# A change to a kernel

A Trainium2 kernel in Tile. Each change is traced through the code before it is run; then its result is given, and at the end why.

## The reference

~~~python
import math
import jax, jax.numpy as jnp
from jax import lax
import numpy as np
D_MODEL = 1024
BATCH = 1
SEQ = 512
DEPTH = 2
HEAD_DIM = 64
A_GROUPS = ((128, 1), (512, 4), (2048, 16))
A_HEADS_PER_GROUP = 4
A_HEADS = A_HEADS_PER_GROUP * len(A_GROUPS)
A_WIDTH = A_HEADS * HEAD_DIM
B_HEADS = D_MODEL // HEAD_DIM
B_WIDTH = B_HEADS * HEAD_DIM
N_A = DEPTH // 2
N_B = DEPTH - N_A
D_FF = 2816
CONV_W = 3
ROPE_DIM = HEAD_DIM // 4
ROPE_THETA = 500000.0
BLK = 128
EPS = 1e-6
NEG = -1e30
kernel_name = "yoco_dilated_fox_convffn_trunk"
def rms_norm(x, g):
    x32 = x.astype(jnp.float32)
    y = x32 * lax.rsqrt(jnp.mean(x32 * x32, axis=-1, keepdims=True) + EPS)
    return (y * g.astype(jnp.float32)).astype(x.dtype)
def rope_tables(T):
    pos = jnp.arange(T, dtype=jnp.float32)
    inv = ROPE_THETA ** (-jnp.arange(0, ROPE_DIM, 2, dtype=jnp.float32) / ROPE_DIM)
    ang = pos[:, None] * inv[None, :]
    return jnp.cos(ang), jnp.sin(ang)
def apply_rope(t, cos, sin):
    half = ROPE_DIM // 2
    c = cos[None, :, None, :].astype(t.dtype)
    s = sin[None, :, None, :].astype(t.dtype)
    x1 = t[..., :half]
    x2 = t[..., half:ROPE_DIM]
    return jnp.concatenate([x1 * c - x2 * s, x2 * c + x1 * s, t[..., ROPE_DIM:]], axis=-1)
def banded_attention(q, k, v, n_back):
    N, L, H, D = q.shape
    nb = L // BLK
    qb = q.reshape(N, nb, BLK, H, D)
    kb = k.reshape(N, nb, BLK, H, D)
    vb = v.reshape(N, nb, BLK, H, D)
    def with_prev(t):
        prev = jnp.pad(t[:, :-1], ((0, 0), (1, 0), (0, 0), (0, 0), (0, 0)))
        return jnp.concatenate([prev, t], axis=2)
    kc, vc = with_prev(kb), with_prev(vb)
    s = jnp.einsum('nbqhd,nbkhd->nbhqk', qb, kc).astype(jnp.float32) * (D ** -0.5)
    rel = (jnp.arange(BLK)[:, None] + BLK) - jnp.arange(2 * BLK)[None, :]
    band = (rel >= 0) & (rel <= n_back)
    has_prev = (jnp.arange(nb)[:, None, None] > 0) | (jnp.arange(2 * BLK)[None, None, :] >= BLK)
    mask = band[None] & has_prev
    s = jnp.where(mask[None, :, None], s, NEG)
    m = jnp.max(s, axis=-1, keepdims=True)
    p = jnp.exp(s - m)
    l = jnp.sum(p, axis=-1, keepdims=True)
    o = jnp.einsum('nbhqk,nbkhd->nbqhd', (p / l).astype(v.dtype), vc)
    lse = (m + jnp.log(l))[..., 0]
    return o.reshape(N, L, H, D), lse.transpose(0, 1, 3, 2).reshape(N, L, H)
def dilated_mixer(xn, w_qkv, w_o, cos, sin):
    B, T, _ = xn.shape
    qkv = xn @ w_qkv
    q, k, v = jnp.split(qkv, 3, axis=-1)
    q = apply_rope(q.reshape(B, T, A_HEADS, HEAD_DIM), cos, sin)
    k = apply_rope(k.reshape(B, T, A_HEADS, HEAD_DIM), cos, sin)
    v = v.reshape(B, T, A_HEADS, HEAD_DIM)
    G = A_HEADS_PER_GROUP
    outs, lses = [], []
    for g, (window, r) in enumerate(A_GROUPS):
        L = T // r
        Lp = -(-L // BLK) * BLK
        def gather(t):
            t = t[:, :, g * G:(g + 1) * G].reshape(B, L, r, G, HEAD_DIM)
            t = t.transpose(0, 2, 1, 3, 4).reshape(B * r, L, G, HEAD_DIM)
            return jnp.pad(t, ((0, 0), (0, Lp - L), (0, 0), (0, 0)))
        o, lse = banded_attention(gather(q), gather(k), gather(v), window // r)
        o = o[:, :L].reshape(B, r, L, G, HEAD_DIM).transpose(0, 2, 1, 3, 4).reshape(B, T, G, HEAD_DIM)
        lse = lse[:, :L].reshape(B, r, L, G).transpose(0, 2, 1, 3).reshape(B, T, G)
        outs.append(o)
        lses.append(lse)
    alpha = jax.nn.softmax(jnp.stack(lses, axis=0), axis=0)
    o = jnp.concatenate([outs[g] * alpha[g][..., None].astype(outs[g].dtype)
                         for g in range(len(A_GROUPS))], axis=2)
    return o.reshape(B, T, A_WIDTH) @ w_o
def fox_mixer(xn, w_q, w_o, k, v, c):
    B, T, _ = xn.shape
    q = (xn @ w_q).reshape(B, T, B_HEADS, HEAD_DIM)
    c_t = c.transpose(0, 2, 1)
    scale = HEAD_DIM ** -0.5
    outs = []
    for i in range(T // BLK):
        q0, q1 = i * BLK, (i + 1) * BLK
        s = jnp.einsum('bqhd,bkhd->bhqk', q[:, q0:q1], k[:, :q1]).astype(jnp.float32) * scale
        s = s + (c_t[:, :, q0:q1, None] - c_t[:, :, None, :q1])
        causal = jnp.arange(q0, q1)[:, None] >= jnp.arange(q1)[None, :]
        s = jnp.where(causal, s, NEG)
        p = jax.nn.softmax(s, axis=-1).astype(v.dtype)
        outs.append(jnp.einsum('bhqk,bkhd->bqhd', p, v[:, :q1]))
    o = jnp.concatenate(outs, axis=1)
    return o.reshape(B, T, B_WIDTH) @ w_o
def conv_ffn(xn, w_up, cw, cb, w_down):
    a = xn @ w_up
    T = a.shape[1]
    ap = jnp.pad(a, ((0, 0), (CONV_W - 1, 0), (0, 0)))
    a = sum(ap[:, j:j + T] * cw[j] for j in range(CONV_W)) + cb
    gate, val = jnp.split(a, 2, axis=-1)
    return (jax.nn.gelu(gate, approximate=True) * val) @ w_down
def setup_inputs(seed: int = 0) -> dict:
    key = jax.random.key(seed)
    ks = jax.random.split(key, 14)
    def nrm(k, shape, fan_in):
        return jax.random.normal(k, shape, jnp.float32) * fan_in ** -0.5
    return {
        "x": jax.random.normal(ks[0], (BATCH, SEQ, D_MODEL), jnp.float32),
        "norm_gains": 1.0 + 0.05 * jax.random.normal(ks[1], (DEPTH, 4, D_MODEL), jnp.float32),
        "w_qkv_a": nrm(ks[2], (N_A, D_MODEL, 3 * A_WIDTH), D_MODEL),
        "w_o_a": nrm(ks[3], (N_A, A_WIDTH, D_MODEL), A_WIDTH),
        "w_q_b": nrm(ks[4], (N_B, D_MODEL, B_WIDTH), D_MODEL),
        "w_o_b": nrm(ks[5], (N_B, B_WIDTH, D_MODEL), B_WIDTH),
        "kv_norm": 1.0 + 0.05 * jax.random.normal(ks[6], (D_MODEL,), jnp.float32),
        "w_kvf": nrm(ks[7], (D_MODEL, 2 * B_WIDTH + B_HEADS), D_MODEL),
        "b_f": 3.0 + 0.5 * jax.random.normal(ks[8], (B_HEADS,), jnp.float32),
        "w_up": nrm(ks[9], (DEPTH, D_MODEL, 2 * D_FF), D_MODEL),
        "conv_w": nrm(ks[10], (DEPTH, CONV_W, 2 * D_FF), CONV_W),
        "conv_b": 0.01 * jax.random.normal(ks[11], (DEPTH, 2 * D_FF), jnp.float32),
        "w_down": nrm(ks[12], (DEPTH, D_FF, D_MODEL), D_FF),
    }
def reference(x, norm_gains, w_qkv_a, w_o_a, w_q_b, w_o_b, kv_norm, w_kvf, b_f,
              w_up, conv_w, conv_b, w_down):
    B, T, _ = x.shape
    cos, sin = rope_tables(T)
    h = x
    k_sh = v_sh = c_sh = None
    for l in range(DEPTH):
        g = norm_gains[l]
        if l < N_A:
            mix = dilated_mixer(rms_norm(h, g[0]), w_qkv_a[l], w_o_a[l], cos, sin)
        else:
            if l == N_A:
                kvf = rms_norm(h, kv_norm) @ w_kvf
                k_sh = kvf[..., :B_WIDTH].reshape(B, T, B_HEADS, HEAD_DIM)
                v_sh = kvf[..., B_WIDTH:2 * B_WIDTH].reshape(B, T, B_HEADS, HEAD_DIM)
                log_f = jax.nn.log_sigmoid((kvf[..., 2 * B_WIDTH:] + b_f).astype(jnp.float32))
                c_sh = jnp.cumsum(log_f, axis=1)
            j = l - N_A
            mix = fox_mixer(rms_norm(h, g[0]), w_q_b[j], w_o_b[j], k_sh, v_sh, c_sh)
        h = h + rms_norm(mix, g[1])
        f = conv_ffn(rms_norm(h, g[2]), w_up[l], conv_w[l], conv_b[l], w_down[l])
        h = h + rms_norm(f, g[3])
    return h
_drawn_inputs = setup_inputs
def setup_inputs(seed=0):
    import zlib
    import numpy as np
    out = dict(_drawn_inputs(seed))
    spreads = {}
    factors = {'conv_b': 4.734}
    for name, (base, spread) in spreads.items():
        noise = np.random.default_rng([zlib.crc32(name.encode()), seed]).standard_normal(out[name].shape)
        drawn = base * np.exp(spread * noise) if base else spread * noise
        out[name] = __import__('jax').numpy.asarray(drawn.astype(out[name].dtype))
    for name, factor in factors.items():
        out[name] = (out[name] * factor).astype(out[name].dtype)
    return out
~~~

## The kernel

This version passes the check below. Parts that the changes do not touch are left out, as marked.

~~~python
from contextlib import ExitStack
from itertools import chain
import concourse.bass as bass
import concourse.tile as tile
from concourse import mybir
from concourse.masks import make_identity
from concourse._compat import with_exitstack
F32 = mybir.dt.float32
F32R = mybir.dt.float32r
BF16 = mybir.dt.bfloat16
AF = mybir.ActivationFunctionType
ALU = mybir.AluOpType
D = 1024
T = 512
NB = 4
# ... lines 16 to 23 left out
ND = NF // 2
LAST = 3
class Weights:
    def __init__(self, nc, new_raw, new_pair, pieces):
# ... lines 28 to 31 left out
        self.n_dma = self.n_split = self.n_get = 0
    def load(self, n):
        while self.n_dma < min(n, len(self.pieces)):
            raw = self.new_raw(self.n_dma)
            for dst, src in self.pieces[self.n_dma](raw):
                self.nc.sync.dma_start(dst, src)
            self.raw[self.n_dma] = raw
            self.n_dma += 1
    def high(self, minus=False, copy=None):
        if self.n_split < len(self.pieces):
            self.load(self.n_split + 1 + self.ahead_dma)
            raw, pair = self.raw.pop(self.n_split), self.new_pair()
            if self.n_split in self.keep:
                self.keep[self.n_split] = raw
            scales = self.scales.get(self.n_split)
            if scales is None:
                (copy or self.nc.scalar.copy)(pair[:, 0], raw)
            else:
                for i, g in enumerate(scales):
                    s = slice(i * 1024 // len(scales), (i + 1) * 1024 // len(scales))
                    self.nc.scalar.activation(pair[:, 0, s], raw[:, s], AF.Identity, scale=g)
            self.half_done.append((raw, pair))
            if minus:
                self.minus()
# ... lines 56 to 58 left out
    def low(self):
        if self.half_done:
            raw, pair = self.half_done.pop()
            scales = self.scales.get(self.n_split)
            if scales is None:
                self.nc.vector.tensor_tensor(pair[:, 1], raw, pair[:, 0].bitcast(F32), ALU.subtract)
            else:
                for i, g in enumerate(scales):
                    s = slice(i * 1024 // len(scales), (i + 1) * 1024 // len(scales))
                    self.nc.vector.scalar_tensor_tensor(pair[:, 1, s], raw[:, s], g, pair[:, 0, s].bitcast(F32),
                                                        ALU.mult, ALU.subtract)
            self.ready[self.n_split] = (pair[:, 0], pair[:, 1])
            self.n_split += 1
    def take(self, k):
        self.load(self.n_split + k + self.ahead_dma)
        raws = [self.raw.pop(self.n_split + i) for i in range(k)]
        self.n_split += k
        return raws
    def low_added(self):
        if self.half_done:
            raw, pair = self.half_done.pop()
            self.nc.gpsimd.dma_start(pair[:, 1], raw, accum_op=ALU.add)
            self.ready[self.n_split] = (pair[:, 0], pair[:, 1])
            self.n_split += 1
    def high_added(self):
        self.high(True)
        self.low_added()
    def split(self, n):
        while self.n_split < min(n, len(self.pieces)):
            self.high()
            self.low()
    def get(self):
        self.n_get += 1
        self.split(self.n_get + self.ahead - 1)
        return self.ready.pop(self.n_get - 1)
@with_exitstack
def trunk_kernel(ctx, tc, x, norm_gains, w_qkv_a, w_o_a, w_q_b, w_o_b, kv_norm, w_kvf, b_f,
                 w_up, conv_w, conv_b, w_down, rope, out):
    nc = tc.nc
    act, dve, pool, pe, sp = nc.scalar, nc.vector, nc.gpsimd, nc.tensor, nc.sync
# ... lines 99 to 119 left out
    def add(f):
        pieces.append(f)
    for g in range(3):
        for s in range(4):
            def f(raw, g=g, s=s):
                v = raw.rearrange("p (k t c) -> p k t c", k=2, t=2)
                src = wqkv.rearrange("(k p) (t c) -> p k t c", p=128, c=256)
                return [(v[:, k], src[:, 2 * s + k, g:g + 4:3, :]) for k in range(2)]
# ... lines 128 to 139 left out
    dT = [tc.dram_tile([ND, 128, 2048], F32, name=f"dT{l}") for l in range(2)]
    def add_ffn(l):
# ... lines 142 to 149 left out
        for j in range(ND):
            add(lambda raw, j=j: [(raw[:, 0:512], w_down[l][j * 256:j * 256 + 128, 0:512]),
                                  (raw[:, 512:1024], dT[l][j, :, 0:512])])
            add(lambda raw, j=j: [(raw, dT[l][j, :, 512:1536])])
        add_rows(w_down[l], range(1, NF, 2))
# ... lines 155 to 171 left out
    def new_raw(n):
        if n >= 6:
            return t4([128, 1024], name="wraw")
        if n % 2 == 0:
            early.append(t8([128, 2, 1024], name="wearly"))
        return early[-1][:, n % 2]
    W = Weights(nc, new_raw, lambda: t8([128, 2, 1024], F32R, name="w"), pieces)
    W.keep.update({first_values + i: None for i in range(4)})
    ctx.enter_context(tc.manual_schedule())
    h = cst.tile([128, NB, D], F32, name="h")
    def load_x(i, *blocks):
        s = slice(i * 512, (i + 1) * 512)
        for b in blocks:
            sp.dma_start(h[:, b, s], xv[b * 128:(b + 1) * 128, s])
    def load_gain(src, name):
        t = t4([128, D], name=name)
        sp.dma_start(t, bass.AP(tensor=src.tensor, offset=src.offset, ap=[[0, 128], [1, D]]))
# ... lines 189 to 235 left out
    sp.dma_start(rp, rope)
# ... lines 237 to 241 left out
    def rstd_h(b, between=None):
# ... lines 243 to 247 left out
        if between is not None:
# ... lines 249 to 272 left out
    class Mix:
        def __init__(self, gain):
            self.gain, self.st = gain, {}
        def half(self, b, n, hf, o):
            self.part(b, n, o, H2[hf], n == 1)
# ... lines 278 to 290 left out
        def add(self, b, parts=(slice(0, D),), done=None):
# ... lines 292 to 294 left out
            for s in parts:
                dve.scalar_tensor_tensor(h[:, b, s], m[:, s], r, h[:, b, s], ALU.mult, ALU.add)
                if done is not None:
# ... lines 298 to 302 left out
    def transpose_in(b, xn, xT, between=None):
        pts = []
        for i in range(2):
# ... lines 306 to 308 left out
            pts.append(pt)
        s = slice(b * 128, b * 128 + 128)
        for i, pt in enumerate(pts):
            if i and between is not None:
# ... lines 313 to 315 left out
            dve.tensor_tensor(lo[:, :, s], pt, hi[:, :, s].bitcast(F32), ALU.subtract)
# ... lines 317 to 324 left out
    class Proj:
# ... lines 326 to 332 left out
        def step(self, kc, b, hf):
# ... lines 334 to 336 left out
            if kc == 0:
                self.banks[b, hf] = bank([128, 512], name="acc")
            mm3(self.banks[b, hf], ah[:, s], al[:, s], w[0][:, H2[hf]], w[1][:, H2[hf]], kc == 0, kc == self.KC - 1)
        def both(self, kc, b):
            if (kc, b) not in self.done:
                self.done.add((kc, b))
                for hf in range(2):
                    self.step(kc, b, hf)
        def finish(self, bd, ahead, hook=None, after={}):
            n = self.KC - self.R
            if hook is None:
                for kc in range(n):
                    for b in range(NB):
                        self.both(kc, b)
                    self.w[kc] = None
            else:
                self.weight(n - 1)
                for b in range(NB):
# ... lines 355 to 358 left out
            for b in range(NB):
                for hf in range(2):
                    for i in range(self.R):
                        if b == 0 and hf == 0:
                            W.ahead = ahead + self.R - i
                        self.step(n + i, b, hf)
                    bd.half(b, hf, hf, self.banks[b, hf])
                    if (b, hf) in after:
                        after[b, hf]()
            W.ahead = 4
    class Boundary:
# ... lines 370 to 375 left out
        def half(self, i, n, hf, o):
            b = self.order[i]
            self.mix.half(b, n, hf, o)
# ... lines 379 to 390 left out
        def transpose(self, b):
            if self.xT is None:
                self.xT = new_xT(self.name)
            transpose_in(b, self.xn.pop(b), self.xT)
    class SharedBoundary(Boundary):
# ... lines 396 to 399 left out
        def half(self, i, n, hf, o):
            b = self.order[i]
            self.mix.half(b, n, hf, o)
# ... lines 403 to 414 left out
        def transpose(self, b, later=None):
            if self.xT is None:
                self.xT = new_xT(self.name)
                self.X = [t8([128, 4, T], name=f"xf{i}") for i in range(2)]
                self.nD = tc.dram_tile([NB, 2, 128, T], F32, name="nD")
# ... lines 420 to 422 left out
            for i in range(2):
# ... lines 424 to 428 left out
                pts.append(pt)
                xfs.append(xf)
            for i, xf in enumerate(xfs):
                hi, lo = self.xT[0][i][:, :, s], self.xT[1][i][:, :, s]
                act.copy(hi, xf)
                dve.tensor_tensor(lo, xf, hi.bitcast(F32), ALU.subtract)
            if later is not None:
# ... lines 436 to 443 left out
        def sum(self, name):
            o, a, b = self.parts(name)
            dve.tensor_tensor(o, a, b, ALU.subtract)
# ... lines 447 to 454 left out
        def sum_low(self, name, added):
# ... lines 456 to 459 left out
            else:
                dve.tensor_tensor(lo, o, hi.bitcast(F32), ALU.subtract)
        def load_second(self, kc):
            if kc < KD:
                self.n[kc] = n = t2([128, NB, 128], name="nt")
                s = slice((kc % 4) * 128, (kc % 4) * 128 + 128)
                sp.dma_start(n, self.nD[:, kc // 4, :, s].rearrange("b p t -> p b t"))
        def second(self, xT, kc):
# ... lines 468 to 471 left out
            dve.scalar_tensor_tensor(lo, n, g, hi.bitcast(F32), ALU.mult, ALU.subtract)
    class Final:
# ... lines 474 to 477 left out
        def out(self, b, parts=H2):
            self.mix.add(b, parts, lambda s: sp.dma_start(outv[b * 128:(b + 1) * 128, s], h[:, b, s]))
        def half(self, i, n, hf, o):
            self.mix.half(self.order[i], n, hf, o)
# ... lines 482 to 489 left out
    def first_products(bd, n):
        bd.norm(3)
        outs = [bank([128, T], name="first") for _ in range(n)]
        ws = []
        for i, o in enumerate(outs):
            if i == 1:
                W.ahead -= 1
            ws.append(W.get())
            feat_mm(ws[i], bd.xT, o, LO)
            if i < 2:
                bd.transpose(2 + i)
            if i == 1:
                W.ahead = 2
        for w, o in zip(ws, outs):
            feat_mm(w, bd.xT, o, HI)
        return outs
    def load_conv(l):
        rows = t2([44, 4, 128], name="cv_rows")
        for j in range(3):
            sp.dma_start(rows[:, j, :], conv_w[l, j].rearrange("(c p) -> c p", p=128))
        sp.dma_start(rows[:, 3, :], conv_b[l].rearrange("(c p) -> c p", p=128))
        return rows
    def conv_columns(rows):
        pc = bank([128, 4, 44], name="cv_ps")
        for j in range(4):
            pe.transpose(pc[:, j, :], rows[:, j, :], ident[:44, :44])
        cp = sml.tile([128, 4, 44], F32, tag="conv", name="conv", bufs=1)
        dve.tensor_copy(cp, pc)
        return cp
    def down_sums(pairs, place, queue, lag, behind, steps=False):
        live, n = [], len(pairs)
        def store(i):
            l, j = pairs[i]
            for q, t in enumerate(live[i]):
                queue.dma_start(dT[l][j, :, q * 1024:q * 1024 + 1024], t)
        for i in range(n + lag + behind):
            if i < n:
                l, j = pairs[i]
                a, b = place()
                live.append((a, b))
                r = w_down[l][j * 256:j * 256 + 256, :].rearrange("(c p) d -> c p d", p=128)
                sp.dma_start(a, r[0])
                sp.dma_start(b[:, 0:512], r[1, :, 512:1024])
                sp.dma_start(b[:, 512:1024], r[1, :, 0:512])
            single = steps and i - lag == n - 1
            if single:
                store(i - lag - behind)
            if 0 <= i - lag < n:
                a, b = live[i - lag]
                a0, a1, b0, b1 = a[:, 0:512], a[:, 512:1024], b[:, 0:512], b[:, 512:1024]
                for o, p, m in ((a0, a1, a0), (a1, b0, a1), (b0, b0, a0), (b1, b1, b0)):
                    dve.tensor_tensor(o, p, m, ALU.subtract)
                    if single and o is not b1:
                        yield
# ... lines 544 to 549 stand in the diff
    def in_two():
        return [t4([128, 1024], name="dsums") for _ in range(2)]
    def ffn(l, bd, cp, nxt, ahead):
        hD = tc.dram_tile([NF, 128, T], F32, name="hD")
        sD = tc.dram_tile([ND, 128, 256], F32, name="sD")
        hc = {}
        def biased(c, banks):
            bb = t4([128, 2, T], name="bb")
            for s, ch in ((0, c), (1, NF + c)):
                act.activation(bb[:, s, :], banks[s], AF.Identity, bias=cp[:, 3, ch:ch + 1],
                               scale=cp[:, 2, ch:ch + 1])
            return bb
        def shifted(c, banks, bb, s):
            ps, ch = banks[s], s * NF + c
            for n in (1, 2):
                dve.scalar_tensor_tensor(bb[:, s, n:], ps[:, :T - n], cp[:, 2 - n, ch:ch + 1], bb[:, s, n:],
                                         ALU.mult, ALU.add)
        def taps(c, banks, between=None):
            bb = t4([128, 2, T], name="bb")
            for s, ch in ((0, c), (1, NF + c)):
                act.activation(bb[:, s, :], banks[s], AF.Identity, bias=cp[:, 3, ch:ch + 1],
                               scale=cp[:, 2, ch:ch + 1])
                shifted(c, banks, bb, s)
                if s == 0 and between is not None:
                    between()
            return bb
        gated = []
        def product():
            if gated:
                c, bb = gated.pop()
                if c - 1 in hc:
# ... lines 581 to 583 left out
        def glu(c, bb):
            act.activation(bb[:, 0, :], bb[:, 0, :], AF.Gelu_apprx_tanh)
            gated.append((c, bb))
# ... lines 587 to 591 left out
        def sums_in():
# ... lines 593 to 595 left out
            yield
            dve.tensor_tensor(v[0][:, :, LO], v[0][:, :, HI], v[0][:, :, LO], ALU.subtract)
            dve.tensor_tensor(v[0][:, :, HI], v[1][:, :, HI], v[0][:, :, HI], ALU.subtract)
            yield
            dve.tensor_tensor(v[1][:, :, HI], v[1][:, :, HI], v[0][:, :, LO], ALU.subtract)
            dve.tensor_tensor(v[1][:, :, LO], v[1][:, :, LO], v[1][:, :, HI], ALU.subtract)
            yield
            for X, src in ((XA, v[0]), (XB, v[1])):
                X += [t8([128, 4, T], F32R, name="xsh"), t8([128, 4, T], F32R, name="xsl")]
                for k in (0, 2):
                    s = slice(k, k + 2)
                    act.copy(X[0][:, s], src[:, s])
                    act.activation(X[1][:, s], src[:, s], AF.Copy, scale=-1.0)
                    pool.dma_start(X[1][:, s], src[:, s], accum_op=ALU.add)
                    yield
        W2 = {}
        def grab(more):
            W.load(W.n_split + 1)
            raw = W.raw.pop(W.n_split)
            W.n_split += 1
            W.load(W.n_split + more)
            return raw
        def prepare(p):
            first = p == PAIRS[0]
            def high(a, raw):
                w[a] = t8([128, 2, 1024], F32R, name="w")
                act.copy(w[a][:, 0], raw)
                W2[p, a] = w[a].rearrange("p s (k c) -> p s k c", k=4)
            def low(a, raw, engine=dve):
                engine.tensor_tensor(w[a][:, 1], raw, w[a][:, 0].bitcast(F32), ALU.subtract)
# ... lines 626 to 630 left out
            high("A11", ga)
            if first:
                added("A11", ga)
            yield
            if not first:
                low("A11", ga)
            yield
            va = grab(1)
            s3 = t4([128, 1024], name="wsum")
            dve.tensor_tensor(s3, ga, va, ALU.subtract)
            high("S3", s3)
            yield
            vb = grab(1)
            dve.tensor_tensor(va, va, vb, ALU.add)
            yield
            s2 = t4([128, 1024], name="wsum") if first else ga
            dve.tensor_tensor(s2, va, ga, ALU.subtract)
            high("S2", s2)
            gb = grab(1)
            high("A12", gb)
            yield
            low("S2", s2)
            low("A12", gb, dve if first else pool)
            high("S1", va)
            added("S1", va)
            W.load(W.n_split + 2)
            yield
            low("S3", s3)
            pool.tensor_tensor(gb, gb, s2, ALU.subtract)
            high("A22", vb)
            added("A22", vb)
            W.load(W.n_split + 3)
            yield
            high("S4", gb)
            added("S4", gb)
            yield
        def prepare_last():
            for added in (False, True, False, False):
                W.high(added)
                (W.low_added if added else W.low)()
                yield
            pair_sums(0)
            yield
            pair_highs(0)
            pair_sums(1)
            yield
            pair_lows(0)
            yield
# ... lines 679 to 681 left out
        def pair_load(j):
            if j < ND:
                acts[j] = k = t8([128, 1024], name="dact")
                sp.dma_start(k[:, 0:512], hD[2 * j])
                sp.dma_start(k[:, s2_], hD[2 * j + 1, :, 256:512])
        def pair_sums(j):
            pair_load(j + 1)
            k = acts[j]
            dve.tensor_tensor(k[:, s3_], k[:, a11], k[:, s1_], ALU.subtract)
            dve.tensor_tensor(k[:, s1_], k[:, s1_], k[:, s2_], ALU.add)
            dve.tensor_tensor(k[:, s2_], k[:, s1_], k[:, a11], ALU.subtract)
# ... lines 693 to 698 left out
        def pair_lows(j):
            for w, r in zip(one[j], raws.pop(j)):
                dve.tensor_tensor(w[:, 1], r, w[:, 0].bitcast(F32), ALU.subtract)
        def load_two(j):
            if j < ND:
                later2[j] = k, r4 = t4([128, 768], name="dact2"), t2([128, 512], name="dt4")
                sp.dma_start(k[:, 0:256], sD[j])
                sp.dma_start(k[:, 256:768], hD[2 * j + 1])
                sp.dma_start(r4, dT[l][j, :, 1536:2048])
        def pair_two(j):
# ... lines 709 to 716 left out
            dve.tensor_tensor(k[:, 0:256], k[:, 256:512], k[:, 0:256], ALU.subtract)
            act.copy(ac[:, 1536:2048], r4)
            act.copy(ac[:, 0:768], k)
            dve.tensor_tensor(w[:, 1], r1, w[:, 0].bitcast(F32), ALU.subtract)
            dve.tensor_tensor(t4l, r4, ac[:, 1536:2048].bitcast(F32), ALU.subtract)
            dve.tensor_tensor(ac[:, 768:1536], k, ac[:, 0:768].bitcast(F32), ALU.subtract)
# ... lines 723 to 756 left out
        def down(nxt, ahead):
# ... lines 758 to 779 left out
            one.clear()
# ... lines 781 to 795 left out
            for i, b in enumerate(nxt.order):
                if ahead and i < 3:
                    W.split(W.n_split + 1)
                if b >= 2:
# ... lines 800 to 805 left out
                    if ahead and i == 1:
                        W.split(W.n_split + 1)
                    continue
                narrow = nxt.narrow and i == NB - 1
# ... lines 810 to 833 left out
        first = first_products(bd, 3)
        xT = bd.xT
        first.append(bank([128, T], name="first"))
        up(W.get(), first[3], range(KD))
        extra = sums_in()
        next(extra)
# ... lines 840 to 842 left out
        next(extra)
        W.high_added()
        post(1, first[2:4])
        W.ahead = 1
        steps = prepare(PAIRS[0])
        before = None
        for c in (2, 3):
            banks = [bank([128, T], name="up") for _ in range(2)]
            for s in range(2):
                up(W.get(), banks[s], range(KD))
                if s == 0 and before:
                    product()
                    bb = taps(*before)
                    next(steps)
                    glu(before[0], bb)
                else:
                    next(steps)
                for _ in range(3):
                    next(extra, None)
                if (c, s) != (3, 1):
                    next(steps)
# ... lines 864 to 880 left out
        def ends(pend):
            for c, banks, q, s1, s12 in pend:
                if s1 is not None:
# ... lines 884 to 889 left out
        for p in PAIRS:
# ... lines 891 to 895 left out
            def sums(dst, os, src):
                for q in range(2):
                    dve.tensor_tensor(dst[q] if isinstance(dst, list) else dst[:, q], os[q], src[:, q], ALU.add)
# ... lines 899 to 901 left out
            if p != PAIRS[0]:
                next(ready)
            next(steps)
            bbs = [biased(*pend[0][:2])]
            if p + 1 in PAIRS:
                next(steps)
# ... lines 908 to 911 left out
            next(steps)
# ... lines 913 to 915 left out
            next(steps)
            if p == PAIRS[0]:
                next(ready)
# ... lines 919 to 922 left out
            next(steps)
# ... lines 924 to 927 left out
            next(steps)
# ... lines 929 to 937 left out
            next(steps, None)
# ... lines 939 to 959 left out
        before = NF - 2, banks
# ... lines 961 to 971 left out
        W.ahead = 4
# ... lines 973 to 992 left out
    def reorder(copy, *blocks, parts=(0, 1)):
        for i in parts:
            for b in blocks:
                for part in range(2):
                    src = by_fourth(xT[part][i][:, :, b * 128:b * 128 + 128])
                    dst = xP[part][i].rearrange("p k (r l) -> p k r l", r=4)[:, :, :, b * 32:b * 32 + 32]
                    copy(dst, src.bitcast(F32))
# ... lines 1000 to 1034 left out
    def scores(g, *blocks):
        q, todo = qkT[g], []
        n = 256 if g == 0 else 128
        for b in blocks:
# ... lines 1039 to 1050 left out
            for hh in range(2):
# ... lines 1052 to 1054 left out
                for pr in range(2):
                    if g == 0:
                        todo.append((g, b, 2 * pr + hh, o[hh][:, pr, k0 * 128:], mask0[:, k0 * 128:],
                                     p[:, pr, k0 * 128:]))
                    else:
                        todo.append((g, b, 2 * pr + hh, o[hh][:, pr, :], mask0[:, 128:256] if g == 1 else mask2,
                                     p[:, 2 * hh + pr, :]))
        for n, a in enumerate(todo):
            later_exps.append(softmax(*a))
# ... lines 1064 to 1081 left out
    def stat_out():
        sp.dma_start(sd.rearrange("(b p) c -> p b c", p=128), st0)
    def stat_in():
        sp.dma_start(st[:, 0], sd.rearrange("(l r) c -> l r c", r=4))
    fac = []
    def factors():
# ... lines 1088 to 1093 left out
        dve.tensor_tensor(f, mn[:, None].to_broadcast([128, 3, 4, 4]), m, ALU.subtract)
        act.activation(f, f, AF.Exp)
        for _ in range(2):
            next(down0)
# ... lines 1098 to 1102 left out
        for g in (1, 2):
# ... lines 1104 to 1107 left out
            if g == 1:
                fac.append(t4([128, 4, 4, HD], name="fac"))
                dve.tensor_copy(fac[0], f[:, 0, :, :, None].to_broadcast([128, 4, 4, HD]))
        fac.append(t4([128, 2, T], name="ow"))
# ... lines 1112 to 1136 left out
    def combine(g, pr):
# ... lines 1138 to 1145 left out
        dve.tensor_tensor(lo, t, hi.bitcast(F32), ALU.subtract)
    def v_proj0(between):
        banks = []
        ws = [[t.rearrange("p (k c) -> p k c", k=4) for t in W.get()] for _ in range(2)]
        for b in range(4):
            if b % 2 == 0:
                banks.append(bank([128, 2, 256], name="v_ps"))
# ... lines 1153 to 1166 left out
    L = later
    W.ahead = 1
# ... lines 1169 to 1176 left out
    def low0(b, i, pt, k0=0):
        ks, s = slice(k0, k0 + pt.shape[1]), slice(b * 128, b * 128 + 128)
        dve.tensor_tensor(xT[1][i][:, ks, s], pt, xT[0][i][:, ks, s].bitcast(F32), ALU.subtract)
# ... lines 1180 to 1190 left out
    def first_low(k):
        s, g = slice(512 * k, 512 * k + 512), columns(k)[0]
        dve.scalar_tensor_tensor(w0[:, 1, s], raw0[:, s], g, w0[:, 0, s].bitcast(F32), ALU.mult, ALU.subtract)
# ... lines 1194 to 1207 left out
    W.ready[0] = (w0[:, 0], w0[:, 1])
    W.n_split = 1
# ... lines 1210 to 1227 left out
    W.high()
    W.low()
# ... lines 1230 to 1233 left out
    W.split(3)
# ... lines 1235 to 1239 left out
    W.split(4)
# ... lines 1241 to 1250 left out
    W.split(5)
# ... lines 1252 to 1258 left out
    W.split(6)
# ... lines 1260 to 1263 left out
    W.ahead = 4
    qk_post(0, 3, qk_banks[3])
    reorder(pool.tensor_copy, 2, 3, parts=(1,))
    W.split(9)
    factors_in()
    reorder(act.copy, 2, 3, parts=(0,))
    sums = down_sums([(1, 6), (1, 7)], in_two, sp, 1, 3)
    next(sums)
    def wide_proj(g, name, post, between, sums=range(4)):
        banks = [bank([128, T], name=name) for _ in range(4)]
        for s in range(4):
# ... lines 1275 to 1285 left out
            if s in sums:
                next(down0)
# ... lines 1288 to 1293 left out
    down0 = down_sums([*[(0, j) for j in range(ND)], (1, 8)], in_one, sp, 1, 1, True)
    v_proj0([[L(qk_transpose, 0, 0), L(qk_transpose, 0, 1), L(next, down0)],
             [L(qk_transpose, 0, 2), L(qk_transpose, 0, 3), L(scores, 0, 0, 1), L(next, sums), L(next, down0)]])
    wide_proj(1, "qk_ps", qk_post, [
        [],
        [L(scores, 0, 2, 3), L(next, sums)],
        [L(next, sums)],
        [stat_out, L(next, sums)]])
    wide_proj(2, "qk_ps", qk_post, [
        [L(next, sums)],
        [L(f, g, b) for f, g in ((p_transpose, 0), (qk_transpose, 1)) for b in range(4)],
        [L(scores, 1, 0, 1, 2, 3)],
        [exps, stat_in]])
    W.ahead = 3
    wide_proj(1, "v_ps", v_post, [
        [L(qk_transpose, 2, 0), L(qk_transpose, 2, 1)],
        [L(qk_transpose, 2, 2), L(qk_transpose, 2, 3), L(scores, 2, 0, 1)],
        [L(next, down0), L(next, down0), L(scores, 2, 2, 3), factors],
        []], (0, 1, 3))
    pv(0, 0)
    for b in range(4):
        p_transpose(1, b)
    pv(0, 1)
    weigh(0)
    weigh(1)
    for b in range(4):
        p_transpose(2, b)
    combine(0, 0)
    pv(1, 0)
    pv(1, 1)
    combine(0, 1)
    combine(1, 0)
    pv(2, 0)
    pv(2, 1)
    combine(1, 1)
    combine(2, 0)
    combine(2, 1)
    rows = load_conv(0)
    grow = t2([16, 128], name="g_rows")
    sp.dma_start(grow[0:8, :], kv_norm.rearrange("(k p) -> k p", p=128))
    sp.dma_start(grow[8:16, :], norm_gains[1, 0].rearrange("(k p) -> k p", p=128))
    gcol = sml.tile([128, 16], F32, tag="gcol", name="gcol", bufs=1)
    cp = []
    def late():
        cp.append(conv_columns(rows))
        pg = bank([128, 16], name="g_ps")
# ... lines 1340 to 1350 stand in the diff
    dve.memset(wfp[:, :, 16:32].bitcast(F32), 0.0)
    dve.tensor_copy(wfp[:, :, 0:16], wf)
    dve.tensor_tensor(wfp[:, :, 32:48], wf, wfp[:, :, 0:16].bitcast(F32), ALU.subtract)
    bfc = sml.tile([16, 1], F32, tag="bfc", name="bfc", bufs=1)
    sp.dma_start(bfc, b_f.rearrange("(p o) -> p o", o=1))
    bd2 = SharedBoundary(load_gain(norm_gains[0, 3], "gain03"), gcol, "xk")
    ffn(0, bd, cp[0], bd2, 4)
    kst = {}
    def keep_keys(c, o):
        if c % 2 == 0:
            kst[c // 2] = t8([128, 2, 2, T], F32R, name=f"kst{c // 2}")
        k = kst[c // 2][:, c % 2]
        act.copy(k[:, 0], o)
        dve.tensor_tensor(k[:, 1], o, k[:, 0].bitcast(F32), ALU.subtract)
    def keys(c):
        o = bank([128, T], name="k_ps")
        feat_mm(W.get(), bd2.xT, o, ALL)
        keep_keys(c, o)
    c8 = t2([16, T], name="c8")
    def gates():
        fo = bank([48, T], name="f_ps")
        for kc in range(KD):
            for part in range(2):
                pe.matmul(fo, wfp[:, kc, :], xs(bd2.xT, kc, ALL)[part], start=kc + part == 0,
                          stop=kc + part == KD)
        z = t2([16, T], name="z")
        act.activation(z, fo[0:16], AF.Identity, bias=bfc)
        dve.tensor_tensor(z, fo[32:48], z, ALU.add)
        yield
        u = t2([16, T], name="u")
# ... lines 1381 to 1384 left out
        yield
        dve.tensor_scalar(u, e, 1.0, None, ALU.add)
        dve.scalar_tensor_tensor(e, u, -1.0, e, ALU.add, ALU.subtract)
# ... lines 1388 to 1391 left out
        yield
        dve.tensor_tensor(e, e, u, ALU.mult)
        dve.tensor_tensor(lg, lg, e, ALU.subtract)
        dve.tensor_tensor(z, z, lg, ALU.subtract)
        dve.memset(u, 1.0)
        yield
        dve.tensor_tensor_scan(c8, u, z, 0.0, ALU.mult, ALU.add)
        dve.tensor_scalar(c8, c8, 8.0, None, ALU.mult)
        yield
    class Split:
        def __init__(self, raws):
            self.raws, self.w = list(raws), [t8([128, 2, 1024], F32R, name="w") for _ in raws]
            for w, raw in zip(self.w, raws):
                act.copy(w[:, 0], raw)
        def low(self, p, added=False):
            w, raw = self.w[p], self.raws[p]
            if added:
                act.activation(w[:, 1], raw, AF.Copy, scale=-1.0)
                pool.dma_start(w[:, 1], raw, accum_op=ALU.add)
            else:
                dve.tensor_tensor(w[:, 1], raw, w[:, 0].bitcast(F32), ALU.subtract)
            self.raws[p] = None
# ... lines 1414 to 1423 left out
    def right_values(r):
# ... lines 1425 to 1429 left out
        for p in range(2):
            sp.dma_start(two_rows(ts[p]), value_rows(r, 1, p))
        return ts
    bia = {}
    def load_bias(n):
        j, i = divmod(n, 4)
        if j < 8:
# ... lines 1437 to 1439 left out
            sp.dma_start(t[:, :, :m], bass.AP(tensor=s.tensor, offset=s.offset, ap=[[0, 128], [T, 2], [1, m]]))
# ... lines 1441 to 1456 left out
    def q_low(j):
        if j >= 8:
            return
        o, t = qps.pop(j)[0], qT[j]
        dve.tensor_tensor(t[:, 1], o, t[:, 0].bitcast(F32), ALU.subtract)
    cd = tc.dram_tile([4, 16, T], F32, name="cd")
    xTq = [], []
    def query_input(*kcs):
        for kc in kcs:
            if kc % 4 == 0:
                for part, name in zip(xTq, ("xqh", "xql")):
                    part.append(t8([128, 4, T], F32R, name=f"{name}{kc // 4}"))
            bd2.second(xTq, kc)
    first, second = bd2.order[:2], bd2.order[2:]
    gate = gates()
    W.ahead, W.ahead_dma = 1, 1
    wv = [[W.get() for _ in range(2)] for _ in range(2)]
    left = [[W.keep.pop(first_values + 2 * r + p) for p in range(2)] for r in range(2)]
    raw = [(bd2.xT[0][i], bd2.xT[1][i]) for i in range(2)]
    v1, v11 = two_banks("v_ps"), two_banks("v_ps")
    s1 = [t2([128, 512], name="s1") for _ in range(2)]
    def one_block(o, i, part):
        s = slice(256 + i * 128, 384 + i * 128)
        for p in range(2):
            wh, wl = [two_rows(t) for t in wv[part][p]]
            for k in range(2):
                kc = 2 * p + k
                mm3(o, raw[part][0][:, kc, s], raw[part][1][:, kc, s], wh[:, k], wl[:, k], kc == 0, kc == 3)
    one_block(v1[0], 0, 0)
    right = [None, right_values(1)]
    act.copy(s1[0], v1[0])
    W.split(W.n_split + 1)
    one_block(v11[0], 0, 1)
    W.split(W.n_split + 1)
    one_block(v1[1], 1, 0)
    bd2.transpose(second[0], lambda: bd2.norm(second[1]))
    act.copy(s1[1], v1[1])
    right[0] = right_values(0)
    one_block(v11[1], 1, 1)
    wv = None
    W.high()
    kw, kb = [W.get() for _ in range(2)], two_banks("k_ps")
    feat_mm(kw[0], bd2.xT, kb[0], HI)
    bd2.transpose(second[1])
    feat_mm(kw[1], bd2.xT, kb[1], HI)
    bd2.sum("T1")
    bd2.sum_high("T1")
    for p in range(2):
        dve.tensor_tensor(right[1][p], right[0][p], right[1][p], ALU.add)
    W.low()
    wb = Split(right[1])
    feat_mm(kw[0], bd2.xT, kb[0], LO)
    keep_keys(0, kb[0])
    for p in range(2):
        wb.low(p)
    bd2.sum_low("T1", False)
    feat_mm(kw[1], bd2.xT, kb[1], LO)
    keep_keys(1, kb[1])
    kw = kb = None
    W.high_added()
    for p in range(2):
        dve.tensor_tensor(right[0][p], left[0][p], right[0][p], ALU.add)
        dve.tensor_tensor(left[0][p], left[0][p], right[1][p], ALU.add)
    bd2.sum("X3")
    bd2.sum("T2")
    keys(2)
    bd2.sum_high("T2")
    wa = Split(left[0])
    wa.low(1, True)
    wa.low(0)
    bd2.sum_low("T2", False)
    next(gate)
    v4 = two_banks("v_ps")
    values(v4, bd2.S[0], 256, wb)
    wb = None
    for p in range(2):
        dve.tensor_tensor(left[1][p], left[1][p], left[0][p], ALU.add)
    left[0] = None
    right[1] = None
    W.high_added()
    bd2.sum("T4")
    next(gate)
    keys(3)
    next(gate)
    v2 = two_banks("v_ps")
    values(v2, bd2.S[0], 0, wa)
    wa = None
    Vt = [t8([128, 4, 512], name="Vt0")]
    for i in range(2):
        dve.tensor_tensor(Vt[0][:, 2 + i], v11[i], s1[i], ALU.add)
    v11 = None
    wc = Split(left[1])
    left = None
    wc.low(1, True)
    wc.low(0)
    bd2.S.pop(0)
    r = [t2([128, 512], name="vr") for _ in range(2)]
    for i in range(2):
        dve.tensor_tensor(r[i], v2[i], s1[i], ALU.subtract)
    W.high_added()
    keys(4)
    next(gate)
    bd2.sum_high("X3")
    bd2.sum_low("X3", True)
    wd = Split(right[0])
    wd.low(0)
    v3 = two_banks("v_ps")
    values(v3, raw[1], 0, wc)
    wc = None
    last = [t4([128, 1024], name="vraw") for _ in range(2)]
    for p in range(2):
        sp.dma_start(two_rows(last[p]), value_rows(1, 1, p))
    bd2.load_second(0)
    wd.low(1)
    right = None
    for i in range(2):
        dve.tensor_tensor(r[i], r[i], v4[i], ALU.add)
    W.high_added()
    next(gate)
    keys(5)
    for i in range(2):
        dve.tensor_tensor(Vt[0][:, i], v3[i], r[i], ALU.subtract)
    v3 = r = None
    bd2.sum_high("T4")
    bd2.sum_low("T4", False)
    we = Split(last)
    last = None
    for p in range(2):
        we.low(p)
    Vt.append(t8([128, 4, 512], name="Vt1"))
# ... lines 1587 to 1589 left out
    for i in range(2):
        dve.tensor_tensor(r[i], v2[i], s1[i], ALU.subtract)
# ... lines 1592 to 1594 left out
    for i in range(4):
        rel = t2([16, T], name="rel")
        dve.tensor_scalar(rel, c8, -1.0, c8[:, i * 128:i * 128 + 1], ALU.mult, ALU.add)
        sp.dma_start(cd[i], rel)
# ... lines 1599 to 1608 left out
    W.split(W.n_split + 1)
# ... lines 1610 to 1612 left out
    W.ahead = 2
# ... lines 1614 to 1672 left out
    def f_pv(j, i):
        if i == 0:
            ops[j] = bank([128, T], name="o_ps")
        o = ops[j]
        for k in range(i + 1):
            for hh in range(2):
                hd = 2 * j + hh
                pe.matmul(o[64 * hh:64 * hh + 64, i * 128:(i + 1) * 128],
                          Vt[hd // 8][:, k, (hd % 8) * 64:(hd % 8) * 64 + 64], pT[j, i, hh][:, k, :],
                          start=k == 0, stop=k == i)
        del pT[j, i, 0], pT[j, i, 1]
    def f_out_high(j):
        o = ops[j]
        if j % 2 == 0:
            OTb[j // 2] = t8([128, 2, 2, T], F32R, name=f"OTb{j // 2}")
        t = OTb[j // 2]
        act.copy(t[:, 0, j % 2, :], o)
    def f_out_low(j):
        o, t = ops.pop(j), OTb[j // 2]
        dve.tensor_tensor(t[:, 1, j % 2, :], o, t[:, 0, j % 2, :].bitcast(F32), ALU.subtract)
    units = [(j, i) for j in range(8) for i in range(4)]
    po = Proj(8, 4, lambda kc: (OTb[kc // 2][:, 0, kc % 2, :], OTb[kc // 2][:, 1, kc % 2, :]))
    wo = W.n_get + 7
    fill = [(kc, b) for b in range(2) for kc in range(4)]
    W.ahead, W.ahead_dma = 1, 1
    for i in range(3):
        q_part(1, i)
        if i == 0:
            W.split(W.n_get + 1)
    f_mask(0, 0)
# ... lines 1703 to 1709 stand in the diff
        while pv_next < n - 2:
            j, i = units[pv_next]
            pv_next += 1
            f_pv(j, i)
            if i == 3:
                outs.append(j)
    f_scores(0, (0, 1))
    W.ahead_dma = 0
    for n in range(N + 3):
        live = n < N
        if live:
            j, i = units[n]
            load_bias(n + 3)
            if i == 2:
                q_part(j + 2, 1)
                f_scores(j, (2, 3))
                if j + 1 < 8:
                    f_scores(j + 1, (0, 1))
                values_of(n)
        if live:
            f_exp(j, i)
        if 1 <= n <= N:
            f_norm(*units[n - 1])
        if live:
            if n + 1 < N:
                f_mask(*units[n + 1])
            if i == 1:
                q_low(j + 1)
            if i == 2 and j < 2 or (j, i) in ((6, 2), (7, 1)):
                W.low()
            if i == 3 and j:
                f_out_low(j - 1)
            if i != 2:
# ... lines 1743 to 1750 stand in the diff
            W.minus()
            W.low_added()
            if j == 5:
                W.high(copy=dve.tensor_copy)
                W.low()
        if n >= N + 3 - len(fill):
            po.both(*fill[n - N - 3 + len(fill)])
        if n >= N and n % 4 in (0, 2):
            values_of(n)
        while outs:
            f_out_high(outs.pop())
        if live and i == 0:
            q_high(j + 1)
        if live and (i == (j < 2) if j < 6 else (j, i) in ((6, 1), (7, 0))):
            W.high()
        if live and (j, i) in ((0, 1), (1, 1), (2, 1), (3, 1), (4, 1), (4, 3), (5, 2), (6, 1), (7, 0)):
            W.load(W.n_dma + 1)
    for _ in range(3):
        next(down1)
    f_out_low(7)
    W.ahead, W.ahead_dma = 4, 2
    cp = conv_columns(load_conv(1))
    bd = Boundary(load_gain(norm_gains[1, 1], "gain11"), load_gain(norm_gains[1, 2], "gain12"), "xc")
    po.finish(bd, 4)
    ffn(1, bd, cp, Final(load_gain(norm_gains[1, 3], "gain13")), 0)
_INS = ["x", "norm_gains", "w_qkv_a", "w_o_a", "w_q_b", "w_o_b", "kv_norm", "w_kvf", "b_f",
        "w_up", "conv_w", "conv_b", "w_down"]
_OUTS = [((1, 512, 1024), "float32")]
def _rope_table():
    import numpy as np
# ... lines 1781 to 1787 left out
def kernel(**inputs):
# ... lines 1789 to 1796 left out
    for name, a in vals:
        arrays[f"in_{name}_dram"] = a
        args.append(nc.dram_tensor(f"in_{name}_dram", a.shape, _mybir.dt.from_np(a.dtype), kind="ExternalInput").ap())
    for i, (shape, dtype) in enumerate(_OUTS):
        dt = _mybir.dt.from_np(_np.dtype(dtype))
        args.append(nc.dram_tensor(f"out_{i}_dram", shape, dt, kind="ExternalOutput").ap())
# ... lines 1803 to 1806 left out
~~~

## The check

Each version is built for the chip and then run in the instruction-level simulator with its race detector on. The run must end, and the outputs must be finite and agree with the reference within bounds. A version can fail by a data race, a semaphore race, a deadlock, NaN or inf, wrong values, a read of memory that it has not written, or a refusal by the build. The simulator fills memory that was never written with NaN and refuses most reads of bytes that still belong to an earlier tile. Tile gives a tile its slot at its first write; tiles of one tag take their slots in the order in which the code first writes them, while other ready work may be reordered; a deadlock over slots is found when the kernel is built.

## Change 1, to the kernel above

~~~diff
--- before.py
+++ after.py
@@ -544,6 +544,22 @@
             if i >= lag + behind and not single:
                 store(i - lag - behind)
             yield
+    def down_each(pairs):
+        for l, j in pairs:
+            a, b = in_one()
+            r = w_down[l][j * 256:j * 256 + 256, :].rearrange("(c p) d -> c p d", p=128)
+            sp.dma_start(a, r[0])
+            sp.dma_start(b[:, 0:512], r[1, :, 512:1024])
+            sp.dma_start(b[:, 512:1024], r[1, :, 0:512])
+            yield
+            a0, a1, b0, b1 = a[:, 0:512], a[:, 512:1024], b[:, 0:512], b[:, 512:1024]
+            for o, p, m in ((a0, a1, a0), (a1, b0, a1), (b0, b0, a0), (b1, b1, b0)):
+                dve.tensor_tensor(o, p, m, ALU.subtract)
+                if o is a1:
+                    pool.dma_start(dT[l][j, :, 0:1024], a)
+                if o is b1:
+                    pool.dma_start(dT[l][j, :, 1024:2048], b)
+                yield
     def in_one():
         t = t8([128, 2, 1024], name="dsums")
         return t[:, 0], t[:, 1]
@@ -1340,11 +1356,11 @@
         pe.transpose(pg, grow, ident[:16, :16])
         dve.tensor_copy(gcol, pg)
     bd = Boundary(load_gain(norm_gains[0, 1], "gain01"), load_gain(norm_gains[0, 2], "gain02"), "xb")
-    down2 = down_sums([(1, 0), (1, 1)], in_one, pool, 1, 0)
-    more = L(next, down2)
-    next(down2)
+    down2 = down_each([(1, 0), (1, 1)])
+    more = L(next, down2, None)
+    more()
     Proj(6, 4, lambda kc: (OT[kc // 2][:, 0, kc % 2, :], OT[kc // 2][:, 1, kc % 2, :])).finish(
-        bd, 4, late, {(0, 0): more, (1, 0): more})
+        bd, 4, late, {(b, hf): more for b in range(NB) for hf in range(2)})
     wf = t2([128, 8, 16], name="wf")
     sp.dma_start(wf, w_kvf[:, 2048:2064].rearrange("(k p) c -> p k c", p=128))
     wfp = sml.tile([128, 8, 48], F32R, tag="wfp", name="wfp", bufs=1)
@@ -1703,7 +1719,7 @@
     N = len(units)
     pv_next = 0
     down1 = down_sums([(1, 9), (1, 10), (1, 5)], in_one, pool, 2, 0)
-    down2 = down_sums([(1, 2), (1, 3), (1, 4)], in_one, pool, 1, 0)
+    down2 = down_each([(1, 2), (1, 3), (1, 4)])
     outs = []
     def values_of(n):
         nonlocal pv_next
@@ -1743,8 +1759,8 @@
                 q_part(j + 1 + (i > 0), (i + 3) % 4)
             if (j, i) in ((7, 1), (7, 2)):
                 next(down1)
-            if i == 0 and 1 <= j <= 4:
-                next(down2)
+            if 1 <= j <= 4:
+                next(down2, None)
         if 2 <= n < N + 2:
             f_transpose(*units[n - 2])
         if live and i == 1 and 2 <= j < 6:
~~~

### Trace

1. The hunks.
- Hunk 1 adds the generator `down_each(pairs)`. Per pair it takes one `t8([128, 2, 1024], name="dsums")` tile, issues three `sp` loads of `w_down`, four `dve` subtractions and two `pool` stores into `dT[l][j]`, with five yields.
- Hunk 2 makes layer 0's `down2` a `down_each([(1, 0), (1, 1)])`, advanced once, then after each of the 8 `(b, hf)` halves of `finish`.
- Hunk 3 makes the attention's `down2` a `down_each([(1, 2), (1, 3), (1, 4)])`.
- Hunk 4 advances it on every unit with `1 <= j <= 4` and `i != 2`, with default `None`.

2. Steps per pair in `down_each`. A generator runs from one yield to the next.
- Call 1: the loads of `a`, `b[:, 0:512]` and `b[:, 512:1024]`.
- Call 2: `a0 = a1 - a0`.
- Call 3: `a1 = b0 - a1`, then the store `dT[l][j, :, 0:1024] <- a`.
- Call 4: `b0 = b0 - a0`.
- Call 5: `b1 = b1 - b0`, then the store `dT[l][j, :, 1024:2048] <- b`.

The store of `b` comes before the last yield, so no sixth call is needed. Each pair needs exactly 5 calls. The tests `o is a1` and `o is b1` compare the objects placed in the tuple, so each fires once. The arithmetic and column ranges equal those of `down_sums`, whose `store` writes `q * 1024:q * 1024 + 1024` for `a` and `b`. The early store of `a` follows both writes of `a`, and call 4 only reads `a0`.

3. Hunk 2, the old count. `down_sums` with n = 2, lag = 1, behind = 0 runs `range(3)`.
- i = 0: load pair 0.
- i = 1: load pair 1, then subtract and store pair 0.
- i = 2: subtract and store pair 1.

That was three calls: one `next(down2)` plus `(0, 0)` and `(1, 0)`. The old version was complete.

4. Hunk 2, the new count. Is `down_each` driven to its end? Two pairs need 10 calls. `more()` gives one. In `finish`, the loop `for b in range(NB): for hf in range(2):` runs `after[b, hf]()` once per key, 4 × 2 = 8 times. `late` is the hook, and its printed lines do not touch `down2`. The total is 9.

| Call | Site | Work |
|---|---|---|
| 1 | `more()` | loads (1,0) |
| 2 | (0,0) | a0 |
| 3 | (0,1) | a1, store a |
| 4 | (1,0) | b0 |
| 5 | (1,1) | b1, store b |
| 6 | (2,0) | loads (1,1) |
| 7 | (2,1) | a0 |
| 8 | (3,0) | a1, store a |
| 9 | (3,1) | b0 |

Call 10, which is `b1 = b1 - b0` plus `pool.dma_start(dT[1][1, :, 1024:2048], b)`, is not reached. Lines 355 to 358 of `finish` are left out. The passing count in step 3 bounds them: the old `more` had no default, and its three printed calls use all three yields, so a further call there would have raised StopIteration. No printed line calls `more` again, and hunk 3 rebinds `down2`. Columns 1024:2048 of `dT[1][1]` have no store from this generator.

5. Does another writer cover them? The pairs of layer 1 are spread as follows.
- `sums`: (1,6), (1,7).
- `down0`: (1,8).
- First `down2`: (1,0), (1,1).
- Second `down2`: (1,2), (1,3), (1,4).
- `down1`: (1,9), (1,10), (1,5).

With NF = 2816 / 128 = 22 and ND = 11, this names j = 0..10 once each. Pair (1,1) has a single owner, so `dT[1][1, :, 1024:2048]` is never written: 128 × 1024 × 4 bytes.

6. Readers. `add_ffn` holds `add(lambda raw, j=j: [(raw, dT[l][j, :, 512:1536])])`. For l = 1, j = 1 this `sp` load covers columns 1024:1536, which are unwritten. Columns 512:1024 come from the store in call 8. `load_two(1)` holds `sp.dma_start(r4, dT[l][j, :, 1536:2048])`, entirely unwritten. `dT[1]` is a `tc.dram_tile` with its own name, and other rows of it are written, so it is a live allocation. The hole holds never-written memory, which the simulator fills with NaN. The reads fall in `ffn(1, ...)`.

7. Flow of the hole. The piece lands in a `wraw` tile, is copied to the high part `pair[:, 0]` or `w[:, 0]`, and is subtracted for the low part. `r4` goes through `act.copy(ac[:, 1536:2048], r4)` and `dve.tensor_tensor(t4l, r4, ...)`. The matmuls of `down` are in lines left out. These operands are the down-projection weights of rows 256:512 of `w_down[1]`, so NaN enters the accumulated `f`, then the row norm, then `h` and `out` through `Final`. No tag slot is recycled under these DRAM bytes within the printed lines. That makes the NaN fill the more likely first sign, ahead of a refused read of an earlier tile's bytes.

8. Hunk 4, the count. The indentation puts `if 1 <= j <= 4:` inside `if i != 2:`, beside `q_part(j + 1 + (i > 0), ...)`. It fires for i = 0, 1, 3 and j = 1..4, which is 12 calls. Three pairs need 15.
- j = 1: loads (1,2), a0, a1 with store.
- j = 2: b0, b1 with store, loads (1,3).
- j = 3: a0, a1 with store, b0.
- j = 4: b1 with store, loads (1,4), a0.

Pair (1,4) stops after `a0`, so neither store runs and `dT[1][4]` is unwritten in all 2048 columns. Under the other reading, one level out, 16 calls would finish it. The printed indentation gives 12. The piece `(raw[:, 512:1024], dT[l][j, :, 0:512])` for j = 4 reads it, as do the two loads of step 6. This is a second hole, met after j = 1.

9. Operands. The `pool` DMAs copy fp32 SBUF to fp32 DRAM with no cast and no PSUM. The `dve` subtractions have both inputs at partition 0. All are legal.

10. Slots. `down_each` holds one `dsums` tile at a time in the t8 pool, against two at once before, but holds it longer. In layer 0 the first tile lives from call 1 to call 5, beside the weight pairs of `finish`, whose `W.ahead` reaches 4 + 4. The second is first written at call 6 and last read at call 9. In attention a tile is live almost throughout j = 1..4, beside `OTb`, `kst`, `Vt` and the `w` pairs. The pool sizes are in lines 99 to 119, left out, so the slot count cannot be formed. Each tile's readers are `dve` ops and `pool` DMAs placed in trace order, and a cycle would need the pool to run full during the longer lifetime. A deadlock at build remains possible but is not shown by the printed lines.

11. Ordering. Tile draws the semaphores between the stores of `a` and the later reads of `a0`; both are reads, so there is no hazard. The removed `next(down2)` calls carried no manual waits.

12. Weighing. On every schedule, call 10 of the first `down2` is missing and `dT[1][1, :, 1024:2048]` is read unwritten. By the printed indentation, `dT[1][4]` is also missing. A slot deadlock is only possible. The forecast is a failure in layer 1's down projection, with NaN from unwritten DRAM reaching the output. A flagged unwritten read is the second candidate and a slot deadlock the third.

Verdict before the run: it produces NaN or inf (chance of passing: 2 in 100).

### Result

The version produced NaN or inf.

~~~text
NonfiniteError: dT1_76 has 65536 nan elements, 50%
~~~

## Trying a fix

Steps 4 and 6: the message's 65536 NaN elements, 50%, are 128 × 512 of the 128 × 1024 that the load `dT[l][j, :, 512:1536]` takes for pair (1,1). A tenth call after `finish` closes this. Step 8 misreads its indentation: 16 calls run there, and 15 suffice.

~~~diff
--- before.py
+++ after.py
@@ -1362,4 +1362,5 @@
     Proj(6, 4, lambda kc: (OT[kc // 2][:, 0, kc % 2, :], OT[kc // 2][:, 1, kc % 2, :])).finish(
         bd, 4, late, {(b, hf): more for b in range(NB) for hf in range(2)})
+    more()
     wf = t2([128, 8, 16], name="wf")
     sp.dma_start(wf, w_kvf[:, 2048:2064].rearrange("(k p) c -> p k c", p=128))
~~~

The tenth call subtracts into `b1` and stores columns 1024:2048 of `dT[1][1]`, well before layer 1 reads them. It takes no new tile and follows the ninth call directly, so the slot's lifetime grows only by one subtraction and one store. The attention's `if 1 <= j <= 4:` stands beside `if i != 2:`, so its three pairs finish. A different fault hidden behind the NaN remains possible, but little points to one. Chance of passing: 91 in 100.

The patched version passed the check.

The passing run confirms that the missing tenth call was the fault. The patch cures it: the subtraction into `b1` and its store enter the program, at the cost of one printed line and no part of the change. That the attention's 16 calls complete its three pairs follows from the indentation, and the pass bears it out: with 12 calls `dT[1][4]` would have stayed unwritten and been read. The patched version was not run on a chip.

## Why change 1 failed

The deciding rule comes from the code: `down_each` does one stretch of work per `next`, so its last store exists only if the generator is advanced at least five times per pair. A stretch that is not reached is never traced, and the default in `L(next, down2, None)` hides only a call too many, never one too few.

Before the change, `down_sums` needed three calls for these two pairs and got three.

A chip would be harmed too (not run): the store is absent from the program, so layer 1's down projection would use whatever those DRAM bytes hold as weights.

The trace in hindsight. Step 4 decided it.

Step 8 is false, with its echoes in steps 1 ("and `i != 2`") and 12. It puts `if 1 <= j <= 4:` "inside `if i != 2:`" for "12 calls". The line stands level with `if i != 2:`, under `if live:`, as does the sibling test that names `(7, 2)`. It fires 4 × 4 = 16 times where 15 are needed, so `dT[1][4]` is fully written. The patched version leaves that line as it is.

Step 7's path to `out` rested on left-out lines; the failing run stopped at `dT1_76`. The result settles NaN over a refused read, and step 10's slot deadlock did not occur. Step 11 is wrong that Tile draws semaphores between the stores of `a` and the later reads of `a0`: as the step itself says, both are reads, so no dependency lies between them.

To carry over. When a generator that issues instructions is advanced by hand, count the calls needed to reach its last store against the calls that its sites make, reading each site's loop and indentation. Too few calls raise no error and leave the last store out of the program.
